# A change to a kernel

A Trainium2 kernel in Tile. Each change is traced through the code before it is run; then its result is given, and at the end why.

## The inputs

From the reference program:

~~~python
D_MODEL = 1024
BATCH = 1
SEQ = 256
DEPTH = 2
CHUNK = 64
Q_BLOCK = 128
HEAD_DIM = 64
H_SPARSE = 8
H_FOX = 8
H_IDX = 8
D_IDX = 64
TOPK_MAX = 256
ROPE_THETA = 500000.0
ROT_DIM = HEAD_DIM // 4
ROT_DIM_IDX = D_IDX // 4
D_FF = 2816
CONV_W = 3
N_BRANCH = 2
EPS = 1e-6
NEG_INF = -1e30
W_SPARSE = H_SPARSE * HEAD_DIM
W_FOX = H_FOX * HEAD_DIM
IN_SPLITS = (W_SPARSE, HEAD_DIM, HEAD_DIM, H_IDX * D_IDX, D_IDX, H_IDX,
             W_FOX, W_FOX, W_FOX, H_FOX, N_BRANCH * D_MODEL)
N_IN = W_SPARSE + 2 * HEAD_DIM + H_IDX * D_IDX + D_IDX + H_IDX + 3 * W_FOX + H_FOX + N_BRANCH * D_MODEL
kernel_name = "hybrid_dsa_fox_convffn_adaln"
_drawn_inputs = setup_inputs
def setup_inputs(seed: int = 0) -> dict:
    key = jax.random.key(seed)
    ks = jax.random.split(key, 17)
    f32 = jnp.float32
    def nrm(k, shape, fan_in, mult=1.0):
        return jax.random.normal(k, shape, f32) * (mult * fan_in ** -0.5)
    x = jax.random.normal(ks[0], (BATCH, SEQ, D_MODEL), f32)
    c = jax.random.normal(ks[1], (BATCH, D_MODEL), f32)
    offset = jax.random.randint(ks[2], (BATCH, 1), 0, 4096, dtype=jnp.int32)
    positions = offset + jnp.arange(SEQ, dtype=jnp.int32)[None, :]
    mod_w = nrm(ks[3], (DEPTH, D_MODEL, 6 * D_MODEL), D_MODEL, 0.5)
    mod_b = 0.01 * jax.random.normal(ks[4], (DEPTH, 6 * D_MODEL), f32)
    norm1_g = 1.0 + 0.02 * jax.random.normal(ks[5], (DEPTH, D_MODEL), f32)
    norm2_g = 1.0 + 0.02 * jax.random.normal(ks[6], (DEPTH, D_MODEL), f32)
    w_in = nrm(ks[7], (DEPTH, D_MODEL, N_IN), D_MODEL)
    forget_bias = 4.0 + 0.5 * jax.random.normal(ks[8], (DEPTH, H_FOX), f32)
    w_branch_a = nrm(ks[9], (DEPTH, W_SPARSE, D_MODEL), W_SPARSE)
    w_branch_b = nrm(ks[10], (DEPTH, W_FOX, D_MODEL), W_FOX)
    w_out = nrm(ks[11], (DEPTH, D_MODEL, D_MODEL), D_MODEL)
    w_up = nrm(ks[12], (DEPTH, D_MODEL, 2 * D_FF), D_MODEL)
    conv_w = nrm(ks[13], (DEPTH, CONV_W, 2 * D_FF), CONV_W)
    conv_b = 0.01 * jax.random.normal(ks[14], (DEPTH, 2 * D_FF), f32)
    w_down = nrm(ks[15], (DEPTH, D_FF, D_MODEL), D_FF)
    final_g = 1.0 + 0.02 * jax.random.normal(ks[16], (D_MODEL,), f32)
    return {"x": x, "c": c, "positions": positions, "mod_w": mod_w, "mod_b": mod_b,
            "norm1_g": norm1_g, "norm2_g": norm2_g, "w_in": w_in, "forget_bias": forget_bias,
            "w_branch_a": w_branch_a, "w_branch_b": w_branch_b, "w_out": w_out,
            "w_up": w_up, "conv_w": conv_w, "conv_b": conv_b, "w_down": w_down,
            "final_g": final_g}
def setup_inputs(seed=0):
    import zlib
    import numpy as np
    out = dict(_drawn_inputs(seed))
    spreads = {}
    factors = {'norm2_g': 2.849, 'conv_b': 6.203, 'final_g': 2.844}
    for name, (base, spread) in spreads.items():
        noise = np.random.default_rng([zlib.crc32(name.encode()), seed]).standard_normal(out[name].shape)
        drawn = base * np.exp(spread * noise) if base else spread * noise
        out[name] = jnp.asarray(drawn.astype(out[name].dtype))
    for name, factor in factors.items():
        out[name] = (out[name] * factor).astype(out[name].dtype)
    return out
~~~

## The kernel

This version passes the check below.

~~~python
from contextlib import ExitStack
import numpy as np
import concourse.bass as bass
import concourse.tile as tile
from concourse import mybir
from concourse._compat import with_exitstack
F32 = mybir.dt.float32
F32R = mybir.dt.float32r
I32 = mybir.dt.int32
AF = mybir.ActivationFunctionType
OP = mybir.AluOpType
AX = mybir.AxisListType
P = 128
T = 256
D = 1024
KT = D // P
L = 2
NF = 22
DFF = NF * P
EPS = 1e-6
NEG = -1e30
TAKEN = -3e38
SLOT = 1096
RAW = 5
SPLIT = 5
AHEAD = 3
T2 = 5
INV_FREQ = [float.fromhex(s) for s in (
    "0x1.0p+0", "0x1.8d275ep-3", "0x1.341190p-5", "0x1.ddee9cp-8",
    "0x1.72ba44p-10", "0x1.1f91f0p-12", "0x1.be2188p-15", "0x1.5a0f4ep-17")]
TWO_PI = 6.283185307179586
PI_1 = 6.28125
PI_2 = 1.93500518798828125e-3
PI_3 = TWO_PI - PI_1 - PI_2
V_C = 0
V_FG = 8
V_L = 16
V_MODB, V_N1, V_N2, V_CW, V_CB = 0, 48, 56, 64, 64 + 132
V_PER = 64 + 132 + 44
NV = V_L + L * V_PER
@with_exitstack
def hybrid_trunk(ctx: ExitStack, tc: tile.TileContext, xT, vec, fbias, pos, invf,
                 wmod0, wmod, wrow, wqa, wvf, wqkf, wgate, wbr, wout, wup, wdn, out):
    nc = tc.nc
    V, A, PE, G = nc.vector, nc.scalar, nc.tensor, nc.gpsimd
    const = ctx.enter_context(tc.tile_pool(name="const", bufs=1))
    ring = ctx.enter_context(tc.tile_pool(name="ring", bufs=1))
    work = ctx.enter_context(tc.tile_pool(name="work", bufs=1))
    small = ctx.enter_context(tc.tile_pool(name="small", bufs=4))
    psum = ctx.enter_context(tc.tile_pool(name="psum", bufs=4, space=bass.MemoryType.PSUM))
    ctx.enter_context(tc.manual_schedule())
    BUFS = {"A": 4, "B": 2, "C": 1, "M": 1}
    def bank(tag):
        return psum.tile([P, 512], F32, name="ps" + tag, tag=tag, bufs=BUFS[tag])
    def halves(b):
        return b.rearrange("p (a t) -> p a t", a=2)
    def f(ap):
        return ap.bitcast(F32)
    def mm3(o, wh, wl, ah, al, start, stop, flip=False, **kw):
        if flip:
            pairs = ((ah, wh), (ah, wl), (al, wh))
        else:
            pairs = ((wh, ah), (wh, al), (wl, ah))
        for i, (st, mv) in enumerate(pairs):
            PE.matmul(o, st, mv, start=start and i == 0, stop=stop and i == 2, **kw)
    steps = []
    def add(fn, *chunks, ahead=None):
        steps.append((fn, chunks, AHEAD if ahead is None else ahead))
    def run_steps():
        flow = [c for _, cs, _ in steps for c in cs]
        order = [i for i, c in enumerate(flow) if c[2] == "w"]
        raws, got, state = {}, {}, {"load": 0, "split": 0, "done": 0}
        freed = [False] * len(flow)
        def load():
            while state["load"] < len(flow):
                d = state["load"]
                if d >= RAW and not freed[d - RAW]:
                    return
                src, n, _ = flow[d]
                raws[d] = ring.tile([P, SLOT], F32, name="raw", tag="raw", bufs=RAW)
                nc.sync.dma_start(raws[d][:, :n], src)
                state["load"] += 1
        def split(upto):
            while state["split"] < len(order) and state["split"] < upto:
                i = order[state["split"]]
                load()
                if i not in raws:
                    return
                n = flow[i][1]
                hi = ring.tile([P, SLOT], F32R, name="whi", tag="whi", bufs=SPLIT)
                lo = ring.tile([P, SLOT], F32R, name="wlo", tag="wlo", bufs=SPLIT)
                A.activation(hi[:, :n], raws[i][:, :n], AF.Identity)
                V.tensor_tensor(lo[:, :n], raws[i][:, :n], f(hi[:, :n]), op=OP.subtract)
                freed[i] = True
                del raws[i]
                got[i] = (hi, lo)
                state["split"] += 1
                load()
        pos = nw = 0
        load()
        for fn, cs, ahead in steps:
            mine = range(pos, pos + len(cs))
            pos += len(cs)
            w = sum(flow[i][2] == "w" for i in mine)
            split(nw + w)
            split(min(nw + w + ahead, nw + SPLIT))
            load()
            fn(*[got.pop(i) if flow[i][2] == "w" else raws.pop(i) for i in mine])
            for i in mine:
                freed[i] = True
            nw += w
            load()
    x = const.tile([P, KT, T], F32, name="x")
    nc.sync.dma_start(x, xT)
    vc = const.tile([P, NV], F32, name="vc")
    nc.sync.dma_start(vc, vec)
    fb = const.tile([P, L * 8], F32, name="fb")
    nc.sync.dma_start(fb, fbias)
    posi = const.tile([P, 2], I32, name="posi")
    nc.sync.dma_start(posi, pos)
    ivf = const.tile([P, 8], F32, name="ivf")
    nc.sync.dma_start(ivf, invf)
    jp = const.tile([P, P], I32, name="jp")
    G.iota(jp, pattern=[[1, P]], base=0, channel_multiplier=-1)
    ident = const.tile([P, P], F32, name="ident")
    V.tensor_scalar(ident, jp, 0.0, None, op0=OP.is_equal)
    tri = const.tile([P, 3 * P], F32, name="tri")
    V.memset(tri[:, 0:P], 0.0)
    V.tensor_scalar(tri[:, P:2 * P], jp, 0.0, None, op0=OP.is_ge)
    V.memset(tri[:, 2 * P:], 1.0)
    causal = const.tile([P, T], F32, name="causal")
    V.memset(causal[:, 0:P], 0.0)
    V.tensor_scalar(causal[:, P:], jp, 0.0, NEG, op0=OP.is_gt, op1=OP.mult)
    chunked = const.tile([P, T], F32, name="chunked")
    V.memset(chunked, 0.0)
    V.memset(chunked[0:64, P + 64:], NEG)
    ph = const.tile([P, 8], I32, name="ph")
    G.iota(ph, pattern=[[-1, 8]], base=0, channel_multiplier=1)
    e0 = const.tile([P, 8], F32, name="e0")
    V.tensor_scalar(e0, ph, 0.0, -8.0, op0=OP.is_equal, op1=OP.mult)
    e1 = const.tile([P, 8], F32, name="e1")
    V.tensor_scalar(e1, ph, 32.0, -8.0, op0=OP.is_equal, op1=OP.mult)
    e2 = const.tile([P, 8], F32, name="e2")
    V.tensor_add(e2, e0, e1)
    pick = const.tile([P, 8, P], F32R, name="pick")
    V.tensor_copy(pick, e2[:, :, None].to_broadcast([P, 8, P]))
    ones = const.tile([P, 1], F32, name="ones")
    V.memset(ones, 1.0)
    mhalf = const.tile([P, 2], F32, name="mhalf")
    V.memset(mhalf, -0.5)
    cpad = const.tile([P, KT, 32], F32, name="cpad")
    V.memset(cpad, 0.0)
    V.tensor_copy(cpad[:, :, 0], vc[:, V_C:V_C + KT])
    LF = const.tile([P, 2, P], F32, name="LF")
    V.memset(LF, 0.0)
    cum = const.tile([P, T], F32R, name="cum")
    V.memset(f(cum), 0.0)
    KZ = []
    for i in range(4):
        KZ.append((const.tile([P, 2, T], F32R, name=f"kzh{i}"), const.tile([P, 2, T], F32R, name=f"kzl{i}")))
    cc = const.tile([P, 2, 16], F32, name="cc")
    ss = const.tile([P, 2, 16], F32, name="ss")
    def clear_keys():
        for kz in KZ:
            for t in kz:
                G.memset(f(t), 0.0)
    def tables():
        posf = const.tile([P, 2], F32, name="posf")
        V.tensor_copy(posf, posi)
        ang = const.tile([P, 2, 8], F32, name="ang")
        for j in range(2):
            V.tensor_scalar(ang[:, j, :], ivf, posf[:, j:j + 1], None, op0=OP.mult)
        ri = const.tile([P, 2, 8], I32, name="ri")
        nt = const.tile([P, 2, 8], F32, name="nt")
        nh = const.tile([P, 2, 8], F32, name="nh")
        V.tensor_scalar(nt, ang, 1.0 / TWO_PI, None, op0=OP.mult)
        V.tensor_copy(ri, nt)
        V.tensor_copy(nt, ri)
        V.tensor_scalar(nh, nt, 1.0 / 4096.0, None, op0=OP.mult)
        V.tensor_copy(ri, nh)
        V.tensor_copy(nh, ri)
        V.tensor_scalar(nh, nh, 4096.0, None, op0=OP.mult)
        V.tensor_sub(nt, nt, nh)
        for c in (PI_1, PI_2, PI_3):
            for n in (nh, nt):
                V.scalar_tensor_tensor(ang, n, -c, ang, op0=OP.mult, op1=OP.add)
        PI = TWO_PI / 2
        V.tensor_scalar(nt, ang, PI, -TWO_PI, op0=OP.is_gt, op1=OP.mult)
        V.tensor_add(ang, ang, nt)
        V.tensor_scalar(nt, ang, -PI, TWO_PI, op0=OP.is_lt, op1=OP.mult)
        V.tensor_add(ang, ang, nt)
        V.tensor_scalar(ang, ang, 3.1415925, -3.1415925, op0=OP.min, op1=OP.max)
        A.activation(ss[:, :, 8:16], ang, AF.Sin)
        V.scalar_tensor_tensor(nt, ang, -1.0, ang, op0=OP.mult, op1=OP.min)
        V.tensor_scalar(nt, nt, PI / 2, None, op0=OP.add)
        A.activation(cc[:, :, 0:8], nt, AF.Sin)
        V.tensor_copy(cc[:, :, 8:16], cc[:, :, 0:8])
        V.tensor_scalar(ss[:, :, 0:8], ss[:, :, 8:16], -1.0, None, op0=OP.mult)
    MOD = [const.tile([P, 48], F32, name=f"mod{l}") for l in range(L)]
    def mod_rows(s, rows):
        t = bank("M")
        for j in range(2):
            PE.transpose(t[:, j * P:(j + 1) * P], s[:, j * P:(j + 1) * P], ident)
        return t[:, :T].rearrange("p (j g z) -> p g j z", j=2, z=32)[:, :, :, 0]
    def mod_vector(l, v):
        st = {}
        def part(k, raw):
            if k == 0:
                st["acc"] = bank("M")
            for g in range(4):
                PE.matmul(st["acc"][32 * g:32 * g + 32, :T], cpad[:, k, :], raw[:, g * T:(g + 1) * T],
                          start=k == 0, stop=k == KT - 1, tile_position=(0, 32 * g))
            if k == KT - 1:
                s = work.tile([P, T], F32, name="mods", tag="t1", bufs=4)
                A.copy(s, st["acc"][:, :T])
                st["s"] = s
        def finish():
            r = mod_rows(st["s"], 4)
            o = V_L + l * V_PER + V_MODB + 8 * v
            V.tensor_tensor(MOD[l][:, 8 * v:8 * v + 8].rearrange("p (g j) -> p g j", j=2), r,
                            vc[:, o:o + 8].rearrange("p (g j) -> p g j", j=2), op=OP.add)
        return [(lambda raw, k=k: part(k, raw), (wmod[l, v, k], D, "m")) for k in range(KT)], finish
    ACC = {}
    def square(n):
        s = work.tile([P, T], F32, name="sq", tag="t1", bufs=4)
        A.activation(s, x[:, n, :], AF.Square)
        return s
    def sq_add(n):
        if n == 0:
            ACC["a"] = work.tile([P, T], F32, name="sqacc")
            A.activation(ACC["a"], x[:, n, :], AF.Square)
        else:
            s = square(n)
            V.tensor_add(ACC["a"], ACC["a"], s)
    def sum_rows(sp, a, start, stop):
        for j in range(2):
            PE.matmul(sp[:, j:j + 1], a[:, j * P:(j + 1) * P], ones, start=start and j == 0,
                      stop=stop and j == 1, skip_group_check=True)
    def rstd_rows(sp=None):
        if sp is None:
            sp = bank("C")
            sum_rows(sp, ACC["a"], True, True)
        v = small.tile([P, 2], F32, name="var")
        V.tensor_scalar(v, sp[:, 0:2], 1.0 / D, EPS, op0=OP.mult, op1=OP.add)
        r = small.tile([P, 2], F32, name="rstd")
        G.tensor_tensor(r, v, mhalf, op=OP.pow)
        rb = bank("C")
        for j in range(2):
            PE.matmul(rb[:, j * P:(j + 1) * P], r[:, j:j + 1].to_broadcast([P, P]), ident,
                      start=True, stop=True)
        s = work.tile([P, T], F32, name="rb")
        A.copy(s, rb[:, :T])
        return s
    def gains(l, gain, scale, k0=0, k1=KT):
        if k0 == 0:
            ACC["g"] = small.tile([P, KT], F32, name="gain")
        o = V_L + l * V_PER + gain
        V.scalar_tensor_tensor(ACC["g"][:, k0:k1], MOD[l][:, scale + k0:scale + k1], 1.0,
                               vc[:, o + k0:o + k1], op0=OP.add, op1=OP.mult)
    def h_block(l, k, rb, shift, hh, hl):
        t = work.tile([P, T], F32, name="ht", tag="t1", bufs=4)
        V.scalar_tensor_tensor(t, x[:, k, :], ACC["g"][:, k:k + 1], rb, op0=OP.mult, op1=OP.mult)
        sh = MOD[l][:, shift + k:shift + k + 1]
        A.activation(hh[:, k, :], t, AF.Identity, bias=sh)
        V.scalar_tensor_tensor(hl[:, k, :], t, sh, f(hh[:, k, :]), op0=OP.add, op1=OP.subtract)
    def project(o, w, hh, hl, kts=KT, base=0):
        wh, wl = w
        for k in range(kts):
            c = slice(base + k * P, base + (k + 1) * P)
            mm3(o, wh[:, c], wl[:, c], hh[:, k, :], hl[:, k, :], k == 0, k == kts - 1)
    def rows_block(tiles, k, w, base, split, hh, hl):
        wh, wl = w
        for j in range(2):
            sl = slice(j * P, (j + 1) * P)
            for i, (a, m) in enumerate(((hh, wh), (hh, wl), (hl, wh))):
                for c, (c0, c1) in enumerate(split):
                    PE.matmul(tiles[j][c][:, :c1 - c0], a[:, k, sl], m[:, base + c0:base + c1],
                              start=k == 0 and i == 0, stop=k == KT - 1 and i == 2)
    def rope(X):
        xv = X[:, :, 0:576].rearrange("p j (h d) -> p j h d", d=64)
        t1 = work.tile([P, 2, 9, 16], F32, name="rp1")
        t2 = work.tile([P, 2, 9, 16], F32, name="rp2")
        V.tensor_tensor(t1, xv[:, :, :, 0:16], cc[:, :, None, :].to_broadcast([P, 2, 9, 16]), op=OP.mult)
        V.tensor_tensor(t2[:, :, :, 0:8], xv[:, :, :, 8:16],
                        ss[:, :, None, 0:8].to_broadcast([P, 2, 9, 8]), op=OP.mult)
        V.tensor_tensor(t2[:, :, :, 8:16], xv[:, :, :, 0:8],
                        ss[:, :, None, 8:16].to_broadcast([P, 2, 9, 8]), op=OP.mult)
        V.tensor_tensor(xv[:, :, :, 0:16], t1, t2, op=OP.add)
        V.tensor_copy(X[:, :, 576:640], X[:, :, 512:576])
    def split_kz(kz, ps):
        kh, kl = kz
        for h in range(2):
            sl = slice(64 * h, 64 * h + 64)
            A.copy(kh[sl, h, :], ps[sl, :])
        for h in range(2):
            sl = slice(64 * h, 64 * h + 64)
            V.tensor_tensor(kl[sl, h, :], ps[sl, :], f(kh[sl, h, :]), op=OP.subtract)
    def keys_T(X, kz):
        b = bank("C")
        for j in range(2):
            PE.transpose(b[:, j * P:(j + 1) * P], X[:, j, 512:640], ident)
        split_kz(kz, b[:, :T])
    def queries_T(X, half):
        b = bank("B")
        for p in range(2):
            for j in range(2):
                c = (2 * half + p) * P
                PE.transpose(b[:, p * T + j * P:p * T + (j + 1) * P], X[:, j, c:c + P], ident)
        qh = work.tile([P, 2, T], F32R, name="qh", bufs=2)
        ql = work.tile([P, 2, T], F32R, name="ql", bufs=2)
        A.copy(qh, halves(b))
        V.tensor_tensor(ql, halves(b), f(qh), op=OP.subtract)
        return qh, ql
    def attention(p, q, kz, vals, masks, oh, ol, forget=None):
        st = {}
        kh, kl = kz
        def logits():
            qh, ql = q() if callable(q) else q
            st["lg"], st["sm"] = [], []
            for qb in range(2):
                nk = P * (qb + 1)
                sl = slice(qb * P, (qb + 1) * P)
                s = halves(bank("B"))
                for h in range(2):
                    mm3(s[:, h, :], kh[:, h, :], kl[:, h, :], qh[:, sl], ql[:, sl], True,
                        forget is None, flip=True)
                    if forget is not None:
                        PE.matmul(s[:, h, :], pick[:, 2 * p + h, :], cum, start=False, stop=True)
                lg = work.tile([P, 2, T], F32, name="lg", tag="t2", bufs=T2)
                mx = small.tile([P, 2], F32, name="mx")
                for h in range(2):
                    V.tensor_tensor_reduce(out=lg[:, h, :nk], in0=s[:, h, :nk], in1=masks[qb], op0=OP.add,
                                           op1=OP.max, scale=1.0, scalar=-3.0e38, accum_out=mx[:, h:h + 1])
                nb = small.tile([P, 2], F32, name="nb")
                if forget is None:
                    V.tensor_scalar(nb, mx, -0.125, None, op0=OP.mult)
                else:
                    cq = forget[:, qb, 2 * p:2 * p + 2]
                    V.scalar_tensor_tensor(nb, mx, 0.125, cq, op0=OP.mult, op1=OP.add)
                    V.tensor_sub(nb, cq, nb)
                sm = small.tile([P, 2], F32, name="sm")
                for h in range(2):
                    A.activation(lg[:, h, :nk], lg[:, h, :nk], AF.Exp, bias=nb[:, h:h + 1], scale=0.125,
                                 accum_out=sm[:, h:h + 1])
                st["lg"].append(lg)
                st["sm"].append(sm)
        def weigh():
            for qb in range(2):
                nk = P * (qb + 1)
                lg, rs = st["lg"][qb], small.tile([P, 2], F32, name="rs")
                V.reciprocal(rs, st["sm"][qb])
                for h in range(2):
                    V.tensor_scalar(lg[:, h, :nk], lg[:, h, :nk], rs[:, h:h + 1], None, op0=OP.mult)
        def turn():
            P0 = work.tile([P, 2, T], F32, name="pt0", bufs=2)
            P1 = work.tile([P, 2, P], F32, name="pt1", bufs=2)
            t0, t1 = halves(bank("A")), bank("A").rearrange("p (a t) -> p a t", a=4)
            for qb in range(2):
                for h in range(2):
                    PE.transpose(t0[:, h, qb * P:(qb + 1) * P], st["lg"][qb][:, h, 0:P], ident)
            A.copy(P0, t0)
            for h in range(2):
                PE.transpose(t1[:, h, :], st["lg"][1][:, h, P:T], ident)
            A.copy(P1, t1[:, 0:2])
            st["p"] = P0, P1
        def mix():
            P0, P1 = st["p"]
            o = bank("A")
            for kt in range(2):
                for h in range(2):
                    hs = slice(64 * h, 64 * h + 64)
                    PE.matmul(o[hs, 0:T] if kt == 0 else o[hs, P:T], vals(kt, h),
                              P0[:, h, :] if kt == 0 else P1[:, h, :], start=kt == 0, stop=kt == 1,
                              tile_position=(0, 64 * h))
            A.copy(oh[:, p, :], o[:, :T])
            V.tensor_tensor(ol[:, p, :], o[:, :T], f(oh[:, p, :]), op=OP.subtract)
        return logits, weigh, turn, mix
    def residual(n, ps, gcol, l):
        V.scalar_tensor_tensor(x[:, n, :], ps, MOD[l][:, gcol + n:gcol + n + 1], x[:, n, :],
                               op0=OP.mult, op1=OP.add)
    def begin():
        for n in range(KT):
            sq_add(n)
    add(begin, ahead=0)
    add(tables, ahead=0)
    HH = {}
    spare = []
    def mixer(l, first_rb):
        S = {}
        def start():
            HH["h"] = work.tile([P, KT, T], F32R, name="hh"), work.tile([P, KT, T], F32R, name="hl")
            S["idx"] = [[bank("A") for _ in range(2)] for _ in range(2)]
            S["fox"] = [halves(bank("B")) for _ in range(2)]
            S["rb"] = first_rb()
        def rows(k, w, part):
            hh, hl = HH["h"]
            if part == 0:
                rows_block(S["idx"], k, w, 0, ((0, 320), (320, 584)), hh, hl)
                return
            for p in range(2):
                for i in range(2):
                    c = slice(584 + (2 * p + i) * P, 584 + (2 * p + i + 1) * P)
                    mm3(S["fox"][p][:, i, :], w[0][:, c], w[1][:, c], hh[:, k, :], hl[:, k, :],
                        k == 0 and i == 0, k == KT - 1 and i == 1, skip_group_check=True)
        if l == 0:
            def mod_mm(k, a, b):
                S["ma"] = bank("M")
                for half, raw in enumerate((a, b)):
                    for g in range(4):
                        PE.matmul(S["ma"][32 * g:32 * g + 32, :T], cpad[:, 4 * half + g, :],
                                  raw[:, g * T:(g + 1) * T], start=half == 0, stop=half == 1,
                                  tile_position=(0, 32 * g))
                S["ms"] = work.tile([P, T], F32, name="mods", tag="t1", bufs=4)
                A.copy(S["ms"], S["ma"][:, :T])
            def mod_fin(k):
                r = mod_rows(S["ms"], 1)
                t = small.tile([P, 2], F32, name="modr")
                V.tensor_reduce(t, r.rearrange("p g j -> p j g"), axis=AX.X, op=OP.add)
                o = V_L + V_MODB + k
                V.tensor_tensor(MOD[0][:, k:k + 9:8], t, vc[:, o:o + 9:8], op=OP.add)
                gains(0, V_N1, 8, k, k + 1)
                h_block(0, k, S["rb"], 0, *HH["h"])
            mchunks = [[(wmod0[k, i], D, "m") for i in range(2)] for k in range(KT)]
            add(lambda a, b: (start(), mod_mm(0, a, b), mod_fin(0)), *mchunks[0], ahead=0)
            for k in range(KT):
                if k + 1 < KT:
                    add(lambda a, b, k=k: mod_mm(k + 1, a, b), *mchunks[k + 1], ahead=0)
                def go(w, k=k):
                    rows(k, w, 0)
                    if k + 1 < KT:
                        mod_fin(k + 1)
                    rows(k, w, 1)
                    if k == 2:
                        clear_keys()
                add(go, (wrow[l, k], 1096, "w"), ahead=0 if k + 2 < KT else None)
        else:
            def first():
                start()
                gains(l, V_N1, 8)
                for k in range(2):
                    h_block(l, k, S["rb"], 0, *HH["h"])
            add(first)
            def go(k, w):
                if k + 2 < KT:
                    h_block(l, k + 2, S["rb"], 0, *HH["h"])
                rows(k, w, 0)
                rows(k, w, 1)
            for k in range(KT):
                add(lambda w, k=k: go(k, w), (wrow[l, k], 1096, "w"))
        gt, QF = {}, {}
        def gate(n, i):
            def unit(w):
                if "t" not in gt:
                    gt["t"] = work.tile([P, 8, 2, T], F32, name="gt")
                b = bank("A")
                project(b[:, :T], w, *HH["h"])
                A.activation(gt["t"][:, n, i], b[:, :T], AF.Tanh, scale=0.5)
            return unit, (wgate[l, n, i], D, "w")
        def fox_q(p, b):
            qh = work.tile([P, T], F32R, name="gh", bufs=4)
            ql = work.tile([P, T], F32R, name="gl", bufs=4)
            A.copy(qh, b)
            V.tensor_tensor(ql, b, f(qh), op=OP.subtract)
            QF[p] = qh, ql
        def fox(p, i):
            def unit(w):
                b = bank("A")
                project(b[:, :T], w, *HH["h"])
                if i == 0:
                    fox_q(p, b[:, :T])
                else:
                    split_kz(KZ[2 + p % 2], b[:, :T])
            return unit, (wqkf[l, p - 2, i], D, "w")
        units = [gate(n, i) for n in range(8) for i in range(2)]
        mods = []
        def bulk(n=1):
            for _ in range(n):
                if units:
                    add(*units.pop(0))
                if mods:
                    add(*mods.pop(0))
        XI, XA = {}, {}
        def evac_idx():
            XI["x"] = X = work.tile([P, 2, 640], F32, name="X")
            XI["w"] = wi = work.tile([P, 2, 8], F32, name="wi", bufs=2)
            it = S["idx"]
            for j in range(2):
                A.copy(X[:, j, 0:320], it[j][0][:, :320])
                V.tensor_copy(X[:, j, 320:576], it[j][1][:, :256])
                V.tensor_scalar(wi[:, j, :], it[j][1][:, 256:264], 8.0 ** -0.5, None, op0=OP.mult)
            rope(X)
            for p in range(2):
                fox_q(p, S["fox"][p][:, 0, :])
                split_kz(KZ[2 + p], S["fox"][p][:, 1, :])
        add(evac_idx)
        bulk(2)
        def idx_T():
            keys_T(XI["x"], KZ[0])
            XI["q"] = [queries_T(XI["x"], i) for i in range(2)]
        add(idx_T)
        def qa_start():
            S["qa"] = [[bank("A") for _ in range(2)] for _ in range(2)]
        add(qa_start)
        def qa(k):
            add(lambda w: rows_block(S["qa"], k, w, 0, ((0, 320), (320, 640)), *HH["h"]),
                (wqa[l, k], 640, "w"))
        SC = [None, None]
        def idx_scores(qb, p):
            nk = P * (qb + 1)
            if p == 0:
                SC[qb] = work.tile([P, T], F32, name=f"sc{qb}")
            sc = SC[qb]
            adm = chunked[:, P:] if qb == 0 else chunked
            qh, ql = (t[:, p % 2, qb * P:(qb + 1) * P] for t in XI["q"][p // 2])
            s = halves(bank("B"))
            for h in range(2):
                mm3(s[:, h, :], KZ[0][0][:, h, :], KZ[0][1][:, h, :], qh, ql, True, True, flip=True)
            r = work.tile([P, 2, T], F32, name="relu", tag="t2", bufs=T2)
            A.activation(r[:, :, :nk], s[:, :, :nk], AF.Relu, scale=0.125)
            for h in range(2):
                i = 2 * p + h
                V.scalar_tensor_tensor(sc[:, :nk], r[:, h, :nk], XI["w"][:, qb, i:i + 1],
                                       adm if i == 0 else sc[:, :nk], op0=OP.mult, op1=OP.add)
        def best(qb, i):
            nk = P * (qb + 1)
            cur = SC[qb][:, :nk]
            m8 = small.tile([P, 8], F32, name="m8")
            V.max(out=m8, in_=cur)
            V.match_replace(out=cur, in_to_replace=m8, in_values=cur, imm_value=TAKEN)
            if i == 7:
                V.tensor_scalar(cur, cur, -1e38, NEG, op0=OP.is_gt, op1=OP.mult)
        top = [lambda qb=qb, i=i: best(qb, i) for qb in range(2) for i in range(8)]
        def tops(n=1):
            for _ in range(n):
                if top:
                    add(top.pop(0))
        for k in range(8):
            qa(k)
            add(lambda k=k: idx_scores(k // 4, k % 4))
            if k >= 4:
                tops(2)
        def evac_qa():
            XA["x"] = X = work.tile([P, 2, 640], F32, name="X")
            S["va"] = work.tile([P, 2, 64], F32, name="va")
            for j in range(2):
                A.copy(X[:, j, 0:320], S["qa"][j][0][:, :320])
                A.copy(X[:, j, 320:576], S["qa"][j][1][:, :256])
                A.copy(S["va"][:, j, :], S["qa"][j][1][:, 256:320])
        add(evac_qa)
        bulk(2)
        def vf_start():
            S["vfp"] = [[bank("A") for _ in range(2)] for _ in range(2)]
        add(vf_start)
        for k in range(8):
            add(lambda w, k=k: rows_block(S["vfp"], k, w, 0, ((0, 256), (256, 520)), *HH["h"]),
                (wvf[l, k], 520, "w"))
            tops(1)
        def evac_vf():
            S["vf"] = vf = work.tile([P, 2, 512], F32, name="vf")
            z = small.tile([P, 2, 8], F32, name="z")
            for j in range(2):
                V.tensor_add(z[:, j, :], S["vfp"][j][1][:, 256:264], fb[:, l * 8:l * 8 + 8])
                A.copy(vf[:, j, 256:512], S["vfp"][j][1][:, :256])
                A.copy(vf[:, j, 0:256], S["vfp"][j][0][:, :256])
            e = small.tile([P, 2, 8], F32, name="e")
            u = small.tile([P, 2, 8], F32, name="u")
            u2 = small.tile([P, 2, 8], F32, name="u2")
            pl = small.tile([P, 2, 8], F32, name="pl")
            V.scalar_tensor_tensor(e, z, -1.0, z, op0=OP.mult, op1=OP.min)
            A.activation(e, e, AF.Exp)
            V.tensor_scalar(u, e, 2.0, None, op0=OP.add)
            V.reciprocal(u, u)
            V.tensor_tensor(u, u, e, op=OP.mult)
            V.tensor_tensor(u2, u, u, op=OP.mult)
            V.tensor_scalar(pl, u2, 1.0 / 17, None, op0=OP.mult)
            for c in (15, 13, 11, 9, 7, 5, 3):
                V.scalar_tensor_tensor(pl, pl, 1.0 / c, u2, op0=OP.add, op1=OP.mult)
            V.scalar_tensor_tensor(pl, pl, 1.0, u, op0=OP.add, op1=OP.mult)
            V.tensor_scalar(pl, pl, -2.0, None, op0=OP.mult)
            V.scalar_tensor_tensor(LF[:, :, 0:8], z, 0.0, pl, op0=OP.min, op1=OP.add)
            V.tensor_copy(LF[:, :, 32:40], LF[:, :, 0:8])
        add(evac_vf)
        bulk(2)
        def decay():
            cp = bank("C")
            PE.matmul(cp[:, :T], LF[:, 0, :], tri[:, P:3 * P], start=True, stop=False)
            PE.matmul(cp[:, :T], LF[:, 1, :], tri[:, 0:2 * P], start=False, stop=True)
            PE.matmul(cp[:, T:T + 8], tri[:, P:2 * P], LF[:, 0, 0:8], start=True, stop=True)
            PE.matmul(cp[:, T + 8:T + 16], tri[:, 2 * P:], LF[:, 0, 0:8], start=True, stop=False)
            PE.matmul(cp[:, T + 8:T + 16], tri[:, P:2 * P], LF[:, 1, 0:8], start=False, stop=True)
            ch = work.tile([P, T], F32R, name="ch")
            A.copy(cum[0:32, :], cp[0:32, :T])
            A.copy(ch[32:64, :], cp[32:64, :T])
            V.tensor_tensor(cum[32:64, :], cp[32:64, :T], f(ch[32:64, :]), op=OP.subtract)
            S["cq"] = cq = work.tile([P, 2, 8], F32, name="cq", bufs=2)
            V.tensor_copy(cq, cp[:, T:T + 16].rearrange("p (a b) -> p a b", a=2))
        add(decay)
        bulk(1)
        cm = [causal[:, P:], causal]
        def outs():
            for n in ("oah", "oal", "obh", "obl"):
                S[n] = work.tile([P, 4, T], F32R, name=n)
            rope(XA["x"])
            keys_T(XA["x"], KZ[1])
        add(outs)
        pairs = []
        def mk(kind, p):
            st = {}
            def call(i):
                if i == 0:
                    if kind == "F":
                        st["a"] = attention(
                            p, QF[p], KZ[2 + p % 2],
                            lambda s, h: S["vf"][:, s, (2 * p + h) * 64:(2 * p + h + 1) * 64],
                            cm, S["obh"], S["obl"], S["cq"])
                    else:
                        if p % 2 == 0:
                            XA["q"] = queries_T(XA["x"], p // 2)
                        q = XA["q"][0][:, p % 2, :], XA["q"][1][:, p % 2, :]
                        st["a"] = attention(p, q, KZ[1], lambda s, h: S["va"][:, s, :],
                                            [SC[0][:, :P], SC[1]], S["oah"], S["oal"])
                st["a"][i]()
            return call
        for kind, p in (("F", 0), ("F", 1), ("A", 0), ("F", 2), ("A", 1), ("F", 3), ("A", 2), ("A", 3)):
            pairs.append(mk(kind, p))
        if l == 0:
            for v in (2, 3, 4):
                ms, fin = mod_vector(0, v)
                mods += ms + [(fin,)]
        units[:0] = [fox(p, i) for p in (2, 3) for i in range(2)]
        for i in range(9):
            if i < 8:
                add(lambda i=i: pairs[i](0))
            if i > 0:
                add(lambda i=i: pairs[i - 1](2))
            bulk(1)
            if i < 8:
                add(lambda i=i: pairs[i](1))
            if i > 0:
                add(lambda i=i: pairs[i - 1](3))
            bulk(1)
        while units:
            bulk(1)
        def branch(n, w):
            if n == 0:
                S["z"] = work.tile([P, KT, T], F32R, name="hh"), work.tile([P, KT, T], F32R, name="hl")
            zh, zl = S["z"]
            b = halves(bank("A"))
            project(b[:, 0, :], w, S["oah"], S["oal"], 4)
            project(b[:, 1, :], w, S["obh"], S["obl"], 4, 512)
            y = work.tile([P, 2, T], F32, name="y", tag="t2", bufs=T2)
            V.scalar_tensor_tensor(y, gt["t"][:, n], 1.0, b, op0=OP.add, op1=OP.mult)
            V.tensor_add(y[:, 0], y[:, 0], y[:, 1])
            A.activation(zh[:, n, :], y[:, 0], AF.Identity, scale=0.5)
            V.scalar_tensor_tensor(zl[:, n, :], y[:, 0], 0.5, f(zh[:, n, :]), op0=OP.mult, op1=OP.subtract)
        def merge(n, w):
            b = bank("A")
            project(b[:, :T], w, *S["z"])
            residual(n, b[:, :T], 16, l)
            sq_add(n)
        for n in range(8):
            add(lambda w, n=n: branch(n, w), (wbr[l, n], D, "w"))
            bulk(1)
        while mods:
            bulk(1)
        for n in range(8):
            add(lambda w, n=n: merge(n, w), (wout[l, n], D, "w"))
    def ffn(l):
        S = {}
        vo = V_L + l * V_PER
        fill, fin = mod_vector(0, 5) if l == 0 else ([], None)
        def start():
            sp = bank("C")
            sum_rows(sp, ACC["a"], True, True)
            S["sp"] = sp
        def start2():
            S["h"] = work.tile([P, KT, T], F32R, name="hh"), work.tile([P, KT, T], F32R, name="hl")
            rb = rstd_rows(S["sp"])
            gains(l, V_N2, 32)
            S["rb"] = rb
            S["acc"] = [halves(bank("A")) for _ in range(4)]
        for m in fill[:5]:
            add(*m)
        add(start)
        add(start2)
        for m in fill[5:]:
            add(*m)
        if fin:
            add(fin)
        G_ = {}
        def up(fi, i, w):
            if i == 0:
                S["u", fi] = halves(bank("B"))
            project(S["u", fi][:, i, :], w, *S["h"])
        def first_ups(*ws):
            for q in range(2):
                S["u", q] = halves(bank("B"))
            for k in range(2):
                h_block(l, k, S["rb"], 24, *S["h"])
            for k in range(KT):
                if k + 2 < KT:
                    h_block(l, k + 2, S["rb"], 24, *S["h"])
                c = slice(k * P, (k + 1) * P)
                for q in range(2):
                    for i in range(2):
                        wh, wl = ws[2 * q + i]
                        mm3(S["u", q][:, i, :], wh[:, c], wl[:, c], S["h"][0][:, k, :], S["h"][1][:, k, :],
                            k == 0 and i == 0, k == KT - 1 and i == 1, skip_group_check=True)
        def conv(fi):
            b = S.pop(("u", fi))
            us = work.tile([P, 2, T], F32, name="us", tag="t2", bufs=T2)
            y = work.tile([P, 2, T], F32, name="y", tag="t2", bufs=T2)
            A.copy(us, b)
            col = lambda t, i: vc[:, vo + t + fi + NF * i:vo + t + fi + NF * i + 1]
            for i in range(2):
                A.activation(y[:, i], us[:, i], AF.Identity, bias=col(V_CB, i), scale=col(V_CW + 88, i))
                for s, t in ((1, V_CW + 44), (2, V_CW)):
                    V.scalar_tensor_tensor(y[:, i, s:], us[:, i, :T - s], col(t, i), y[:, i, s:],
                                           op0=OP.mult, op1=OP.add)
            A.activation(y[:, 0], y[:, 0], AF.Silu)
            V.tensor_tensor(y[:, 0], y[:, 0], y[:, 1], op=OP.mult)
            gh = work.tile([P, T], F32R, name="gh", bufs=4)
            gl = work.tile([P, T], F32R, name="gl", bufs=4)
            A.activation(gh, y[:, 0], AF.Identity)
            V.tensor_tensor(gl, y[:, 0], f(gh), op=OP.subtract)
            G_[fi] = gh, gl
        def down(fi, w, ns=range(8)):
            gh, gl = G_[fi]
            wh, wl = w
            for n in ns:
                mm3(S["acc"][n // 2][:, n % 2, :], wh[:, n * P:(n + 1) * P], wl[:, n * P:(n + 1) * P],
                    gh, gl, fi == 0 and n % 2 == 0, fi == NF - 1 and n % 2 == 1, skip_group_check=True)
        nxt = []
        hold = []
        if l + 1 < L:
            for v in range(6):
                ms, fin1 = mod_vector(l + 1, v)
                nxt += ms + [(fin1,)]
            nxt, hold = nxt[:-9], nxt[-9:]
        def more(n):
            for _ in range(n):
                if nxt:
                    add(*nxt.pop(0))
        add(first_ups, *[(wup[l, q, i], D, "w") for q in range(2) for i in range(2)])
        add(lambda: (conv(0), conv(1)))
        for fi in range(2, NF):
            for i in range(2):
                add(lambda w, fi=fi, i=i: up(fi, i, w), (wup[l, fi, i], D, "w"))
                more(1)
            add(lambda fi=fi: conv(fi))
            add(lambda w, fi=fi: down(fi - 2, w), (wdn[l, fi - 2], D, "w"))
            more(1)
        while nxt:
            more(1)
        def last(wa, wb):
            S["sp"] = sp = bank("C")
            sq = []
            for b in range(4):
                ns = (2 * b, 2 * b + 1)
                down(NF - 2, wa, ns)
                down(NF - 1, wb, ns)
                for n in ns:
                    residual(n, S["acc"][b][:, n % 2, :], 40, l)
                    sq.append((n, square(n)))
                while sq and (sq[0][0] < 2 * b or b == 3):
                    n, s = sq.pop(0)
                    sum_rows(sp, s, n == 0, n == KT - 1)
        add(last, (wdn[l, NF - 2], D, "w"), (wdn[l, NF - 1], D, "w"))
        return S, hold
    mixer(0, rstd_rows)
    for l in range(L):
        S, hold = ffn(l)
        if l + 1 < L:
            for m in hold:
                add(*m)
            mixer(l + 1, lambda S=S: rstd_rows(S["sp"]))
    def finish():
        rb = rstd_rows(S["sp"])
        for k in range(KT):
            V.scalar_tensor_tensor(x[:, k, :], x[:, k, :], vc[:, V_FG + k:V_FG + k + 1], rb,
                                   op0=OP.mult, op1=OP.mult)
            if k % 2:
                nc.sync.dma_start(out[:, k - 1:k + 1, :], x[:, k - 1:k + 1, :])
    add(finish)
    run_steps()
_ARGS = ["xT", "vec", "fbias", "pos", "invf", "wmod0", "wmod", "wrow", "wqa", "wvf", "wqkf", "wgate", "wbr",
         "wout", "wup", "wdn"]
def _layout(i):
    c = np.ascontiguousarray
    cols = lambda v: v.reshape(-1, P).T
    tiles = lambda w, n: w.reshape(-1, P, n)
    a = {}
    a["xT"] = c(i["x"][0].T.reshape(KT, P, T).transpose(1, 0, 2))
    vec = [cols(i["c"][0]), cols(i["final_g"])]
    for l in range(L):
        vec += [cols(i["mod_b"][l]), cols(i["norm1_g"][l]), cols(i["norm2_g"][l])]
        vec += [cols(i["conv_w"][l, t]) for t in range(3)] + [cols(i["conv_b"][l])]
    a["vec"] = c(np.concatenate(vec, axis=1))
    a["fbias"] = c(np.broadcast_to(i["forget_bias"].reshape(1, -1), (P, L * 8)))
    a["pos"] = c(i["positions"][0].reshape(2, P).T)
    a["invf"] = c(np.broadcast_to(np.array(INV_FREQ, np.float32), (P, 8)))
    w = i["w_in"]
    m = i["mod_w"]
    a["wmod"] = c(m.reshape(L, KT, P, 6, D).transpose(0, 3, 1, 2, 4))
    m0 = m[0, :, :2 * D].reshape(2, 4, P, 2, KT, P)
    a["wmod0"] = c(m0.transpose(4, 0, 2, 1, 3, 5).reshape(KT, 2, P, D))
    def tiled(m):
        n = m.shape[2] // P
        k = m.shape[1] // P
        return m.reshape(L, k, P, n, P).transpose(0, 3, 2, 1, 4).reshape(L, n, P, k * P)
    q, k = w[:, :, 1224:1736], w[:, :, 1736:2248]
    fox = np.concatenate([np.concatenate([q[:, :, p * P:(p + 1) * P], k[:, :, p * P:(p + 1) * P]], 2) for p in range(2)], 2)
    a["wrow"] = c(np.concatenate([w[:, :, 640:1224], fox], axis=2).reshape(L, KT, P, 1096))
    a["wqa"] = c(w[:, :, 0:640].reshape(L, KT, P, 640))
    a["wvf"] = c(w[:, :, 2248:2768].reshape(L, KT, P, 520))
    a["wqkf"] = c(np.stack([tiled(q), tiled(k)], axis=2)[:, 2:])
    a["wgate"] = c(np.stack([tiled(w[:, :, 2768:3792]), tiled(w[:, :, 3792:4816])], axis=2))
    a["wbr"] = c(np.concatenate([tiled(i["w_branch_a"]), tiled(i["w_branch_b"])], axis=3))
    a["wout"] = c(tiled(i["w_out"]))
    up = i["w_up"]
    a["wup"] = c(np.stack([tiled(up[:, :, :DFF]), tiled(up[:, :, DFF:])], axis=2))
    a["wdn"] = c(i["w_down"].reshape(L, NF, P, D))
    return a
def kernel(**inputs):
    import concourse.bacc as bacc
    from concourse.bass_utils import run_bass_kernel_spmd
    arrays = _layout({k: np.asarray(v) for k, v in inputs.items()})
    nc = bacc.Bacc("TRN2", target_bir_lowering=False, num_devices=1)
    aps = [nc.dram_tensor(n, arrays[n].shape, mybir.dt.from_np(arrays[n].dtype), kind="ExternalInput").ap()
           for n in _ARGS]
    o = nc.dram_tensor("out_0_dram", (P, KT, T), F32, kind="ExternalOutput").ap()
    with tile.TileContext(nc) as tc:
        hybrid_trunk(tc, *aps, o)
    r = run_bass_kernel_spmd(nc, [arrays], core_ids=[0])
    y = r.results[0]["out_0_dram"]
    return np.ascontiguousarray(y.transpose(2, 1, 0).reshape(1, T, D))
~~~

## The check

Each version is built for the chip and then run in the instruction-level simulator with its race detector on. The run must end, and the outputs must be finite and agree with the reference within bounds. A version can fail by a data race, a semaphore race, a deadlock, NaN or inf, wrong values, a read of memory that it has not written, or a refusal by the build. The simulator fills memory that was never written with NaN and refuses most reads of bytes that still belong to an earlier tile. Tile gives a tile its slot at its first write; tiles of one tag take their slots in the order in which the code first writes them, while other ready work may be reordered; a deadlock over slots is found when the kernel is built.

## Change 1, to the kernel above

~~~diff
--- before.py
+++ after.py
@@ -21,7 +21,7 @@
 NEG = -1e30
 TAKEN = -3e38
 SLOT = 1096
-RAW = 5
+RAW = 6
 SPLIT = 5
 AHEAD = 3
 T2 = 5
@@ -142,8 +142,8 @@
     V.tensor_scalar(e1, ph, 32.0, -8.0, op0=OP.is_equal, op1=OP.mult)
     e2 = const.tile([P, 8], F32, name="e2")
     V.tensor_add(e2, e0, e1)
-    pick = const.tile([P, 8, P], F32R, name="pick")
-    V.tensor_copy(pick, e2[:, :, None].to_broadcast([P, 8, P]))
+    pick = const.tile([P, 8], F32R, name="pick")
+    V.tensor_copy(pick, e2)
     ones = const.tile([P, 1], F32, name="ones")
     V.memset(ones, 1.0)
     mhalf = const.tile([P, 2], F32, name="mhalf")
@@ -278,8 +278,8 @@
                               start=k == 0 and i == 0, stop=k == KT - 1 and i == 2)
     def rope(X):
         xv = X[:, :, 0:576].rearrange("p j (h d) -> p j h d", d=64)
-        t1 = work.tile([P, 2, 9, 16], F32, name="rp1")
-        t2 = work.tile([P, 2, 9, 16], F32, name="rp2")
+        t1 = work.tile([P, 2, 9, 16], F32, name="rp1", tag="t2", bufs=T2)
+        t2 = work.tile([P, 2, 9, 16], F32, name="rp2", tag="t2", bufs=T2)
         V.tensor_tensor(t1, xv[:, :, :, 0:16], cc[:, :, None, :].to_broadcast([P, 2, 9, 16]), op=OP.mult)
         V.tensor_tensor(t2[:, :, :, 0:8], xv[:, :, :, 8:16],
                         ss[:, :, None, 0:8].to_broadcast([P, 2, 9, 8]), op=OP.mult)
@@ -325,7 +325,7 @@
                     mm3(s[:, h, :], kh[:, h, :], kl[:, h, :], qh[:, sl], ql[:, sl], True,
                         forget is None, flip=True)
                     if forget is not None:
-                        PE.matmul(s[:, h, :], pick[:, 2 * p + h, :], cum, start=False, stop=True)
+                        PE.matmul(s[:, h, :], pick[:, 2 * p + h:2 * p + h + 1].to_broadcast([P, P]), cum, start=False, stop=True)
                 lg = work.tile([P, 2, T], F32, name="lg", tag="t2", bufs=T2)
                 mx = small.tile([P, 2], F32, name="mx")
                 for h in range(2):
@@ -422,17 +422,18 @@
                 h_block(0, k, S["rb"], 0, *HH["h"])
             mchunks = [[(wmod0[k, i], D, "m") for i in range(2)] for k in range(KT)]
             add(lambda a, b: (start(), mod_mm(0, a, b), mod_fin(0)), *mchunks[0], ahead=0)
+            def go(k, *chunks):
+                if k + 1 < KT:
+                    mod_mm(k + 1, *chunks[:2])
+                rows(k, chunks[-1], 0)
+                if k + 1 < KT:
+                    mod_fin(k + 1)
+                rows(k, chunks[-1], 1)
+                if k == 2:
+                    clear_keys()
             for k in range(KT):
-                if k + 1 < KT:
-                    add(lambda a, b, k=k: mod_mm(k + 1, a, b), *mchunks[k + 1], ahead=0)
-                def go(w, k=k):
-                    rows(k, w, 0)
-                    if k + 1 < KT:
-                        mod_fin(k + 1)
-                    rows(k, w, 1)
-                    if k == 2:
-                        clear_keys()
-                add(go, (wrow[l, k], 1096, "w"), ahead=0 if k + 2 < KT else None)
+                add(lambda *c, k=k: go(k, *c), *(mchunks[k + 1] if k + 1 < KT else ()),
+                    (wrow[l, k], 1096, "w"), ahead=0 if k + 1 < KT else None)
         else:
             def first():
                 start()
~~~

### Trace

1. Hunks in order.
 - `RAW = 6`: tag `raw` in pool `ring` gets one more slot of [128, 1096] fp32, and the `d - RAW` rule in `load()` changes.
 - `pick` shrinks from [P, 8, P] to [P, 8] F32R, and its copy reads `e2` directly.
 - `rp1` and `rp2` leave their own tags for tag `t2`, which has 5 slots.
 - The forget matmul takes a [P,1] column of `pick` broadcast to [P,P] as its stationary operand.
 - In the layer-0 mixer, `mod_mm(k + 1)` and the `wrow` rows step merge into one step `go(k, *chunks)`. The `ahead` condition moves from `k + 2 < KT` to `k + 1 < KT`.

2. Space. The added `raw` slot is 1096·4 = 4384 bytes. `pick` goes from 4096 to 32 bytes, a saving of 4064. `rp1` and `rp2` were 2·9·16·4 = 1152 bytes each, a saving of 2304. A `t2` slot is already 2·256·4 = 2048 bytes, so 1152 fits without raising the tag's maximum. The net is 4384 − 4064 − 2304 = −1984 bytes per partition, and all of these pools stay open for the whole kernel. The footprint shrinks.

3. Could the ring starve with three chunks in one step? The flow is 0,1 = m,m (first step); 2,3,4 = m,m,w (k=0); 5,6,7 (k=1); 8,9,10 (k=2); and so on to 20,21,22 (k=6); 23 = w (k=7).
 - The initial `load()` fills 0..5. `begin` and `tables` have `ahead=0` and call `split(0)`.
 - The first step uses 0 and 1. Both become freed, and 6 and 7 load.
 - k=0: `split(1)` takes i=4, which is in `raws`, and sets `freed[4]`. The next load is d=8, which needs `freed[2]` and stops. `fn` pops `raws` 2 and 3 and `got` 4. Afterwards 8, 9 and 10 load.
 - k=1: i=7 was loaded after the first step. Load d=11 needs `freed[5]` and stops until the step ends; then 11, 12 and 13 load.

4. Middle and last trips. At k=4, `mine` is 14,15,16. Chunk 16 needs `freed[10]`, which was set at k=2. At k=6, `mine` is 20,21,22, and 22 needs `freed[16]`, set at k=4. At k=7, chunk 23 needs `freed[17]`, set at k=5. With `ahead=None` the call is `split(min(7+1+3, 7+5))` = 11, and it returns quietly where a later chunk is not loaded. A step's own chunks number at most 4 (`first_ups`), under 6, so each own chunk d has d − 6 in an earlier step. No `got.pop` can miss.

5. Can more than six raw tiles be live? Load d requires `freed[d-6]`, and the earlier sequential loads required the same of d−7 and below. The live tiles therefore lie in a window of six. `freed[i]` is set only after the subtract that reads `raws[i]` has been written, or after `fn`, so each reusing DMA comes later in code than the last reader of its slot. Tile supplies the wait.

6. Split slots. `whi`/`wlo` have 5 each. `split(min(nw + w + ahead, nw + SPLIT))` still caps live pairs at 5 counted from `nw`. At k<7 only one is held, because `ahead=0`. The last `got` pair is read by `rows(k, chunks[-1], 1)` inside the same step.

7. Arguments. `add(lambda *c, k=k: go(k, *c), ...)` binds k by default, and chunks arrive as (a, b, w). `chunks[:2]` is the two raws and `chunks[-1]` is the (hi, lo) pair. At k=7 only the pair arrives, and `if k + 1 < KT` skips `mod_mm`. `go` is one function, not rebound later in the l == 0 call. `mchunks[k + 1]` reaches index 7 at k=6.

8. Is data order kept? First step: `start()`, `mod_mm(0)`, `mod_fin(0)`, which writes `MOD` columns 0 and 8, the gain column and h block 0. At k=0: `mod_mm(1)`, rows part 0 on block 0, `mod_fin(1)`, rows part 1. Block k+1 is written before `go(k+1)` reads it. At k=6, `mod_fin(7)` writes block 7 for k=7. `clear_keys` still runs at k=2, well before `evac_idx` writes `KZ`.

9. PSUM tag `M` has one slot. The sequence is accumulator, `A.copy` into `ms`, transposes from `mod_rows`, `V.tensor_reduce`, then the next accumulator. Each tile's last reader is written before the next tile's first write, so no slot cycle arises. Could the merge place the weight split's work in a cycle with `mod_mm`? The split on ScalarE and VectorE precedes the modulation matmuls in code and waits only on chunk k's DMA. That DMA reuses a slot whose users belong to earlier steps, so every wait points backwards.

10. `rope` on tag `t2`. `evac_idx` writes `t1`, then `t2`. In layer 0 they are the tag's first users; in layer 1 the earlier users are conv tiles `us` and `y`, whose last readers were written inside `conv`. In `outs`, the earlier users are `relu` tiles, consumed by their two `scalar_tensor_tensor` calls. No `lg` is live then, because the pairs begin after `outs`. Later, up to four `lg` tiles live at once (pair i and pair i−1), leaving one of five, and rope's pair has already been read by the add into `xv`. The writes to `t2[..0:8]` and `t2[..8:16]` cover all 16 columns before the add, so no stale bytes are read.

11. `pick` values. `V.tensor_copy(pick, e2)` writes all [P, 8] from `e2`, 0 or −8 at rows h and 32+h. Both are exact in a rounded format. The old `pick[:, c, :]` was 128 copies of column c; the new operand is column c with step 0 and count 128, for c = 2p+h from 0 to 7. The stationary shape is [128,128] as before, so `s` still gets −8·(cum[h]+cum[32+h]) in all 128 output partitions.

12. Is a step-0 stationary operand legal in F32R? Partitions still come from dim 0, with one row step, and the later dim is an element step of 0. The Trainium skill's tensor-engine page gives fast weight load a column-step range of −1023 to 1024 for non-fp32 weights, which includes 0. `rstd_rows` feeds a `to_broadcast([P, P])` column as fp32 stationary. The start is a multiple of 4 bytes. The Trainium skill does not state a further F32R stride rule, so a small doubt about the builder remains. `pick` is still produced as F32R by the copy, so its rounding producer is unchanged.

13. Weighing. The riskiest new access is the broadcast F32R column in the forget matmul; `V.tensor_copy(pick, e2)` supplies its bytes, and the shape and step fit the operand encoding. The ring arithmetic holds on the first, middle and last trips, and space falls by 1984 bytes. The forecast is that the version passes, with a residual chance of a builder refusal on the F32R step.

Verdict before the run: it passes the check (chance of passing: 90 in 100).

### Result

The version passed the check.

## Why change 1 passed

A near version was refused by the build:

~~~text
ValueError: Not enough space for pool "small" with 2.375 kb per partition, max_allocated=0 in MemoryType.SB. There was 1.9375 kb per partition left
  Pool allocated at kernel.py:49
  line 834, in kernel: hybrid_trunk(tc, *aps, o)
~~~

From that version to this one:

~~~diff
--- before.py
+++ after.py
@@ -143,6 +143,6 @@
     e2 = const.tile([P, 8], F32, name="e2")
     V.tensor_add(e2, e0, e1)
-    pick = const.tile([P, 8, P], F32R, name="pick")
-    V.tensor_copy(pick, e2[:, :, None].to_broadcast([P, 8, P]))
+    pick = const.tile([P, 8], F32R, name="pick")
+    V.tensor_copy(pick, e2)
     ones = const.tile([P, 1], F32, name="ones")
     V.memset(ones, 1.0)
@@ -326,5 +326,5 @@
                         forget is None, flip=True)
                     if forget is not None:
-                        PE.matmul(s[:, h, :], pick[:, 2 * p + h, :], cum, start=False, stop=True)
+                        PE.matmul(s[:, h, :], pick[:, 2 * p + h:2 * p + h + 1].to_broadcast([P, P]), cum, start=False, stop=True)
                 lg = work.tile([P, 2, T], F32, name="lg", tag="t2", bufs=T2)
                 mx = small.tile([P, 2], F32, name="mx")
~~~

The tightest place is SBUF space. `RAW = 6` adds one `raw` slot of 1096·4 = 4384 bytes per partition. Moving `rp1` and `rp2` to tag `t2` gives back 2·1152 = 2304, so those two edits alone grow the footprint by 2080 bytes.

The near version keeps `pick = const.tile([P, 8, P], F32R, name="pick")`, which takes 4096 bytes. Its message says pool "small" needs 2.375 kb (2432 bytes) and 1.9375 kb (1984 bytes) are left, a shortfall of 448.

The line `pick = const.tile([P, 8], F32R, name="pick")` takes 32 bytes and frees 4064. By this sum 6048 bytes remain before `small` and 3616 after it. The rule, that each pool must fit in what is left of the partition, comes from the message.

The smaller tile keeps the values because `pick[:, 2 * p + h:2 * p + h + 1].to_broadcast([P, P])` reads one column 128 times. These are the same 128 copies that the old tile stored, and `V.tensor_copy(pick, e2)` writes that column first. The merged `go` holds three chunks, and `if d >= RAW and not freed[d - RAW]` never makes one of them wait on its own step, since d − 6 lies in an earlier step.

The trace in hindsight. Step 2 decided the space question: 4384 − 4064 − 2304 = −1984 recounts correctly, and the passing footprint shrinks from one that already fitted. Steps 3 and 4 close the ring risk, and their chunk numbers hold. Step 11 closes the values.

One clause of step 9 is false: it says that the weight split "waits only on chunk k's DMA". `whi` and `wlo` have `SPLIT = 5` slots, so from k=5 the split also waits for the matmuls that read the pair of step k−5. Those matmuls are written earlier, so the conclusion that every wait points backwards stands. 

Step 12 left open whether the builder takes a step-0 F32R stationary operand, and rested partly on the fast-weight-load range, which is not a legality rule for this case. The result settles that the build and the simulator accept it; a chip was not run. The trace did not see how close the margin was without the `pick` edit: 448 bytes short.

To carry over. When a ring gains a slot, add every growth and saving in the same change in bytes per partition. When a stored broadcast is replaced by a step-0 read, check that the read names the same column and that its bytes are written first.
